# A change to a kernel

A Trainium2 kernel in Tile. Each change is traced through the code before it is run; then its result is given, and at the end why.

## The reference

~~~python
import jax, jax.numpy as jnp
from jax import lax
import numpy as np
D_MODEL = 1024
BATCH = 1
SEQ = 256
DEPTH = 2
MIX_WIDTH = D_MODEL
POOL_WIDTH = MIX_WIDTH // 2
POOL_WINDOWS = (2, 4, 8, 16)
N_POOL_GROUPS = len(POOL_WINDOWS)
POOL_GROUP = POOL_WIDTH // N_POOL_GROUPS
ATTN_WIDTH = MIX_WIDTH - POOL_WIDTH
HEAD_DIM = 64
N_HEADS = ATTN_WIDTH // HEAD_DIM
N_KV_HEADS = 2
GQA_GROUP = N_HEADS // N_KV_HEADS
WINDOW = 128
BLOCK = 128
Q_OFF = POOL_WIDTH
K_OFF = Q_OFF + N_HEADS * HEAD_DIM
V_OFF = K_OFF + N_KV_HEADS * HEAD_DIM
IN_WIDTH = V_OFF + N_KV_HEADS * HEAD_DIM
N_KEYS = 128
N_EXPERTS = N_KEYS * N_KEYS
PEER_HEADS = 8
PEER_TOPK = 16
D_KEY = 256
D_HALF = D_KEY // 2
PEER_CHUNK = 128
RMS_EPS = 1e-6
N_MOD = 6
kernel_name = "hybrid_pool_swa_peer_adaln_trunk"
def rms_norm(x, g):
    xf = x.astype(jnp.float32)
    y = xf * lax.rsqrt(jnp.mean(xf * xf, axis=-1, keepdims=True) + RMS_EPS)
    return (y * g.astype(jnp.float32)).astype(x.dtype)
def alibi_slopes(n_heads):
    return jnp.exp2(-8.0 * jnp.arange(1, n_heads + 1, dtype=jnp.float32) / n_heads)
def multiscale_pool(p, pool_w, pool_scale):
    B, S, _ = p.shape
    pg = p.reshape(B, S, N_POOL_GROUPS, POOL_GROUP)
    cs = jnp.cumsum(pg.astype(jnp.float32), axis=1)
    pos1 = jnp.arange(1, S + 1, dtype=jnp.float32)
    means = []
    for g, w in enumerate(POOL_WINDOWS):
        cg = cs[:, :, g]
        lag = jnp.pad(cg, ((0, 0), (w, 0), (0, 0)))[:, :S]
        means.append((cg - lag) / jnp.minimum(pos1, float(w))[None, :, None])
    pooled = jnp.stack(means, axis=2).astype(p.dtype) - pg
    mixed = jnp.einsum('bsgc,gcd->bsgd', pooled, pool_w)
    return mixed.reshape(B, S, POOL_WIDTH) * pool_scale
def band_blocks(t, nb):
    B = t.shape[0]
    tb = t.reshape(B, nb, BLOCK, N_KV_HEADS, HEAD_DIM)
    prev = jnp.pad(tb, ((0, 0), (1, 0), (0, 0), (0, 0), (0, 0)))[:, :nb]
    return jnp.concatenate([prev, tb], axis=2)
def sliding_window_attention(q, k, v, sinks):
    B, S = q.shape[:2]
    nb = S // BLOCK
    qb = q.reshape(B, nb, BLOCK, N_KV_HEADS, GQA_GROUP, HEAD_DIM)
    kb = band_blocks(k, nb)
    vb = band_blocks(v, nb)
    scores = jnp.einsum('bnqkgd,bnskd->bnkgqs', qb, kb,
                        preferred_element_type=jnp.float32) * (HEAD_DIM ** -0.5)
    qi = jnp.arange(BLOCK)[:, None]
    sj = jnp.arange(2 * BLOCK)[None, :]
    dist = qi + BLOCK - sj
    band_ok = (dist >= 0) & (dist < WINDOW)
    blk = jnp.arange(nb)[:, None, None]
    valid = band_ok[None] & ((blk > 0) | (sj[None] >= BLOCK))
    slopes = alibi_slopes(N_HEADS).reshape(N_KV_HEADS, GQA_GROUP)
    bias = -slopes[:, :, None, None] * dist.astype(jnp.float32)
    scores = jnp.where(valid[None, :, None, None], scores + bias[None, None], -jnp.inf)
    sink = sinks.astype(jnp.float32).reshape(N_KV_HEADS, GQA_GROUP)[None, None, :, :, None, None]
    sink = jnp.broadcast_to(sink, scores.shape[:-1] + (1,))
    probs = jax.nn.softmax(jnp.concatenate([scores, sink], axis=-1), axis=-1)[..., :-1]
    out = jnp.einsum('bnkgqs,bnskd->bnqkgd', probs.astype(v.dtype), vb)
    return out.reshape(B, S, N_HEADS * HEAD_DIM)
def peer_ffn(h, wq, subkeys, u, v):
    B, S, D = h.shape
    T = B * S
    hf = h.reshape(T, D)
    q = (hf @ wq).reshape(T, PEER_HEADS, 2, D_HALF)
    s = jnp.einsum('thpd,pnd->thpn', q, subkeys, preferred_element_type=jnp.float32)
    top_s, top_i = lax.top_k(s, PEER_TOPK)
    cand = top_s[:, :, 0, :, None] + top_s[:, :, 1, None, :]
    best_s, best_j = lax.top_k(cand.reshape(T, PEER_HEADS, PEER_TOPK * PEER_TOPK), PEER_TOPK)
    i1 = jnp.take_along_axis(top_i[:, :, 0], best_j // PEER_TOPK, axis=-1)
    i2 = jnp.take_along_axis(top_i[:, :, 1], best_j % PEER_TOPK, axis=-1)
    expert = (i1 * N_KEYS + i2).reshape(T, PEER_HEADS * PEER_TOPK)
    gate = jax.nn.softmax(best_s, axis=-1).reshape(T, PEER_HEADS * PEER_TOPK).astype(h.dtype)
    nc = T // PEER_CHUNK
    def expert_block(args):
        hc, ec, gc = args
        uc = jnp.take(u, ec, axis=0)
        a = jnp.einsum('cd,ced->ce', hc, uc)
        act = jax.nn.gelu(a, approximate=False) * gc
        vc = jnp.take(v, ec, axis=0)
        return jnp.einsum('ce,ced->cd', act, vc)
    out = lax.map(expert_block, (hf.reshape(nc, PEER_CHUNK, D),
                                 expert.reshape(nc, PEER_CHUNK, -1),
                                 gate.reshape(nc, PEER_CHUNK, -1)))
    return out.reshape(B, S, D)
def setup_inputs(seed: int = 0) -> dict:
    key = jax.random.key(seed)
    ks = jax.random.split(key, 20)
    f32 = jnp.float32
    nrm = lambda k, shape, s: jax.random.normal(k, shape, f32) * s
    return {
        "x": nrm(ks[0], (BATCH, SEQ, D_MODEL), 1.0),
        "c": nrm(ks[1], (BATCH, D_MODEL), 1.0),
        "w_ada": nrm(ks[2], (DEPTH, D_MODEL, N_MOD * D_MODEL), 0.5 * D_MODEL ** -0.5),
        "b_ada": nrm(ks[3], (DEPTH, N_MOD * D_MODEL), 0.02),
        "norm1_g": 1.0 + nrm(ks[4], (DEPTH, D_MODEL), 0.05),
        "norm2_g": 1.0 + nrm(ks[5], (DEPTH, D_MODEL), 0.05),
        "w_in": nrm(ks[6], (DEPTH, D_MODEL, IN_WIDTH), D_MODEL ** -0.5),
        "pool_w": nrm(ks[7], (DEPTH, N_POOL_GROUPS, POOL_GROUP, POOL_GROUP), POOL_GROUP ** -0.5),
        "pool_scale": 1.0 + nrm(ks[8], (DEPTH, POOL_WIDTH), 0.1),
        "q_norm_g": 1.0 + nrm(ks[9], (DEPTH, HEAD_DIM), 0.05),
        "k_norm_g": 1.0 + nrm(ks[10], (DEPTH, HEAD_DIM), 0.05),
        "attn_sinks": nrm(ks[11], (DEPTH, N_HEADS), 0.5),
        "mix_norm_g": 1.0 + nrm(ks[12], (DEPTH, MIX_WIDTH), 0.05),
        "w_out": nrm(ks[13], (DEPTH, MIX_WIDTH, D_MODEL), MIX_WIDTH ** -0.5),
        "peer_wq": nrm(ks[14], (DEPTH, D_MODEL, PEER_HEADS * D_KEY), D_MODEL ** -0.5),
        "peer_subkeys": nrm(ks[15], (DEPTH, 2, N_KEYS, D_HALF), D_HALF ** -0.5),
        "peer_u": nrm(ks[16], (DEPTH, N_EXPERTS, D_MODEL), D_MODEL ** -0.5),
        "peer_v": nrm(ks[17], (DEPTH, N_EXPERTS, D_MODEL), PEER_HEADS ** -0.5),
    }
def reference(x, c, w_ada, b_ada, norm1_g, norm2_g, w_in, pool_w, pool_scale, q_norm_g,
              k_norm_g, attn_sinks, mix_norm_g, w_out, peer_wq, peer_subkeys, peer_u, peer_v):
    B, S, D = x.shape
    cond = jax.nn.silu(c)
    for l in range(DEPTH):
        mod = (cond @ w_ada[l] + b_ada[l])[:, None, :]
        sh1, sc1, g1, sh2, sc2, g2 = jnp.split(mod, N_MOD, axis=-1)
        h = rms_norm(x, norm1_g[l]) * (1.0 + sc1) + sh1
        proj = h @ w_in[l]
        p = proj[..., :Q_OFF]
        q = proj[..., Q_OFF:K_OFF].reshape(B, S, N_HEADS, HEAD_DIM)
        k = proj[..., K_OFF:V_OFF].reshape(B, S, N_KV_HEADS, HEAD_DIM)
        v = proj[..., V_OFF:].reshape(B, S, N_KV_HEADS, HEAD_DIM)
        q = rms_norm(q, q_norm_g[l])
        k = rms_norm(k, k_norm_g[l])
        pool_out = multiscale_pool(p, pool_w[l], pool_scale[l])
        attn_out = sliding_window_attention(q, k, v, attn_sinks[l])
        y = jnp.concatenate([pool_out, attn_out], axis=-1).reshape(B, S, 2, MIX_WIDTH // 2)
        y = rms_norm(y, jnp.ones((MIX_WIDTH // 2,), jnp.float32)).reshape(B, S, MIX_WIDTH) * mix_norm_g[l]
        x = x + g1 * (y @ w_out[l])
        h2 = rms_norm(x, norm2_g[l]) * (1.0 + sc2) + sh2
        x = x + g2 * peer_ffn(h2, peer_wq[l], peer_subkeys[l], peer_u[l], peer_v[l])
    return x
_drawn_inputs = setup_inputs
def setup_inputs(seed=0):
    import zlib
    import numpy as np
    out = dict(_drawn_inputs(seed))
    spreads = {}
    factors = {'norm2_g': 3.08, 'q_norm_g': 5.081, 'k_norm_g': 5.027, 'attn_sinks': 8.0}
    for name, (base, spread) in spreads.items():
        noise = np.random.default_rng([zlib.crc32(name.encode()), seed]).standard_normal(out[name].shape)
        drawn = base * np.exp(spread * noise) if base else spread * noise
        out[name] = __import__('jax').numpy.asarray(drawn.astype(out[name].dtype))
    for name, factor in factors.items():
        out[name] = (out[name] * factor).astype(out[name].dtype)
    return out
~~~

## The kernel

This version passes the check below. Parts that the changes do not touch are left out, as marked.

~~~python
from contextlib import ExitStack
import concourse.bass as bass
import concourse.tile as tile
from concourse import mybir
from concourse._compat import with_exitstack
F32 = mybir.dt.float32
F16 = mybir.dt.float16
I32 = mybir.dt.int32
U16 = mybir.dt.uint16
AF = mybir.ActivationFunctionType
ALU = mybir.AluOpType
AX = mybir.AxisListType
L = 2
D = 1024
T = 256
P = 128
H = 8
EPS = 1e-6
WS = 256.0
# ... lines 20 to 27 stand in the diff
        self.ap, self.at, self.hi = ap, lo, hi
    def f(self, n, dt=F32):
        w = n if dt in (F32, I32) else (n + 1) // 2
        w = (w + 7) // 8 * 8
        assert self.at + w <= self.hi, (self.at, w, self.hi)
        r = self.ap[:, self.at:self.at + w]
        self.at += w
        if dt != F32:
            r = r.bitcast(dt)
        return r[:, :n]
class Stream:
    def __init__(self, nc, items, raw, hl, ahead_dma, ahead_conv):
# ... lines 40 to 51 stand in the diff
        self.nc.scalar.activation(hi, r, AF.Copy, scale=scale)
# ... lines 53 to 59 stand in the diff
            if scale is not None:
                hi = self.hl.tile([P, 1024], F16, name="hit", tag="hi")
                lo = self.hl.tile([P, 1024], F16, name="lot", tag="lo")
                r = self.rt.pop(i)
                hi, lo = hi[:, :r.shape[1]], lo[:, :r.shape[1]]
                self.split(r, scale, hi, lo)
                self.ct[i] = (hi, lo)
            self.ncv += 1
    def get(self, kind):
        i = self.at
        assert self.items[i][2] == kind, (self.items[i][2], kind)
        self._dma(i + self.ad)
# ... lines 72 to 77 stand in the diff
def trunk(ctx, tc, ins, out):
    nc = tc.nc
    act_e, dve, pe = nc.scalar, nc.vector, nc.tensor
    const = ctx.enter_context(tc.tile_pool(name="const", bufs=1))
    raw = ctx.enter_context(tc.tile_pool(name="raw", bufs=5))
    hl = ctx.enter_context(tc.tile_pool(name="hl", bufs=5))
    oh = ctx.enter_context(tc.tile_pool(name="oh", bufs=2))
    small = ctx.enter_context(tc.tile_pool(name="small", bufs=2))
    ps = ctx.enter_context(tc.tile_pool(name="ps", bufs=2, space=bass.MemoryType.PSUM))
    def pmm():
        return ps.tile([P, 512], F32, name="mm", tag="mm", bufs=2)
    def pacc():
        return ps.tile([P, 512], F32, name="acc", tag="acc", bufs=4)
    def pg():
        return ps.tile([P, 512], F32, name="g", tag="g", bufs=2)
    act = const.tile([P, P * T], F32, name="act")
# ... lines 94 to 100 stand in the diff
    cst = const.tile([P, 256], F32, name="cst")
    ident, blk1 = cst[:, :128], cst[:, 128:256]
    id16 = const.tile([P, 128], F16, name="id16")
    iot = const.tile([P, 128, 2], F16, name="iot")
    iot16 = const.tile([P, 16], F16, name="iot16")
# ... lines 106 to 123 stand in the diff
    def spread(main, bg, lo, hi):
        o = list(main[:lo])
        n = hi - lo
        for i in range(n):
            o += bg[i * len(bg) // n:(i + 1) * len(bg) // n]
            o.append(main[lo + i])
        return o + list(main[hi:])
    SH1, SC1, G1, SH2, SC2, G2 = range(6)
# ... lines 132 to 169 stand in the diff
        o = mod[:, l, SLOT[c], j0:j0 + n]
        dve.tensor_tensor(out=o, in0=src, in1=cols[:, l, c * 8 + j0:c * 8 + j0 + n], op=ALU.add)
# ... lines 172 to 203 stand in the diff
        brow = load_brow(l, c)
        g = dst[c]
# ... lines 206 to 212 stand in the diff
    def load_brow(l, c):
        brow = raw.tile([P, D], F32, name="brow", tag="raw")
        nc.gpsimd.dma_start(brow[0:1, :], ins["brow"][l, 0 if c == G1 else 1])
        return brow
    def mm_u(pt, w, hi, lo):
        wh, wl = (a.rearrange("p (k c) -> p k c", k=8) for a in w)
        n = 0
        for k in range(8):
# ... lines 221 to 281 stand in the diff
        pw = a.f(512)
# ... lines 283 to 295 stand in the diff
        sq = a.f(5 * T).rearrange("p (c t) -> p c t", c=5)
        kraw, kT, vT, vt = a.f(T), a.f(T), a.f(T), a.f(T)
        qT = a.f(4 * T).rearrange("p (c t) -> p c t", c=4)
        A = a.f(256).rearrange("p (t k d) -> p t k d", t=2, k=2)
        rqk = a.f(20)
        y = a.f(2 * D).rearrange("p (t d) -> p t d", t=2)
        PT = [sq[:, 0:4].rearrange("p c t -> p (c t)").rearrange("p (j q) -> p j q", q=128),
              a.f(16 * 128).rearrange("p (j q) -> p j q", q=128)]
        S = [a.f(H * (128 + 128 * n)).rearrange("p (h s) -> p h s", h=H) for n in range(2)]
        mx = [a.f(8) for _ in range(2)]
        den = [a.f(8) for _ in range(2)]
        esk = [a.f(8) for _ in range(2)]
# ... lines 308 to 350 stand in the diff
            else:
                mm_u(pt, pre.pop(0), hhi, hlo)
            return pt
        qss = pg()
        def sums(c):
            for tt in range(2):
                pe.matmul(qss[:, tt * 10 + c * 2:tt * 10 + c * 2 + 2], lhsT=sq[:, c, tt * 128:tt * 128 + 128],
                          rhs=blk1[:, 0:128:64], start=True, stop=True)
# ... lines 359 to 371 stand in the diff
            [P, 2, 2, 64]))
        pt = pg()
        for tt in range(2):
            pe.matmul(pt[:, tt * 128:tt * 128 + 128], lhsT=A[:, tt].rearrange("p k d -> p (k d)"), rhs=ident,
                      start=True, stop=True)
        dve.tensor_tensor(out=kT, in0=kraw, in1=pt[:, :T], op=ALU.mult)
        pt = pg()
        for tt in range(2):
            pe.transpose(pt[:, tt * 128:tt * 128 + 128], vT[:, tt * 128:tt * 128 + 128], ident)
        act_e.copy(vt, pt[:, :T])
        def scores(n):
            w = 128 + 128 * n
            for hp in range(4):
                pt = pacc()
                for hh in range(2):
                    h = hp * 2 + hh
                    j, c = h // 4, h % 4
                    rows = slice(j * 64, j * 64 + 64)
                    pe.matmul(pt[:, hh * 256:hh * 256 + w], lhsT=qT[rows, c, n * 128:n * 128 + 128],
                              rhs=kT[rows, 0:w], start=True, stop=True)
                for hh in range(2):
                    h = hp * 2 + hh
                    i = n * 10 + (1 + h % 4) * 2 + h // 4
# ... lines 395 to 407 stand in the diff
        def apply(n):
            m = 1 + n
            for q4 in range(2 * m):
                pt = pg()
                for e in range(4):
# ... lines 413 to 419 stand in the diff
                for s in range(m):
                    pe.matmul(o[:, h * 64:h * 64 + 64], lhsT=PT[n][:, h * m + s],
                              rhs=vt[:, s * 128 + j * 64:s * 128 + j * 64 + 64], start=s == 0,
                              stop=s == m - 1)
            dve.tensor_tensor(out=y[:, n, 512:1024].rearrange("p (h d) -> p h d", h=H),
                              in0=o.rearrange("p (h d) -> p h d", h=H),
# ... lines 426 to 498 stand in the diff
        nc.gpsimd.dma_start(skt, ins["skt"][l])
        sc = [a.f(16 * 128).rearrange("p (j n) -> p j n", j=16) for _ in range(2)]
        qj = [a.f(T) for _ in range(3)]
        tmp = [a.f(128) for _ in range(2)]
        V = [a.f(256).rearrange("p (j r) -> p j r", j=16) for _ in range(2)]
        I = [a.f(256, U16).rearrange("p (j r) -> p j r", j=16) for _ in range(2)]
        def top16(vals, idx, src, t):
            dve.max(vals[:, 0:8], src)
# ... lines 507 to 510 left out
        def picks():
# ... lines 512 to 546 left out
            s4, s2 = m.bitcast(I32), ja.bitcast(I32)
# ... lines 548 to 568 left out
            for tt in range(2):
# ... lines 570 to 585 left out
                ts = slice(tt * 128, tt * 128 + 128)
# ... lines 587 to 642 left out
        for ip_ in range(64):
# ... lines 644 to 650 left out
            act_e.activation(act[:, ip_ * 512:(ip_ + 1) * 512], pt, AF.Gelu, scale=1.0 / WS)
            if ip_ < 32:
                while done < 10 + (NPICK - 10) * (ip_ + 1) // 31 and done < NPICK:
                    next(pick)
                    done += 1
            else:
                next(gate)
        grow2 = act[:, PRE:PRE + 1024]
# ... lines 659 to 671 stand in the diff
                slot = (i // 2) % 4
# ... lines 673 to 696 stand in the diff
    f = {k: np.asarray(v) for k, v in inputs.items()}
    c = np.ascontiguousarray
    def u_like(w):
        n = w.shape[2] // 128
        return c(w.reshape(L, 8, 128, n, 128).transpose(0, 3, 2, 1, 4).reshape(L, n, 128, 1024))
    def colform(b):
        return b.reshape(L, -1, 128).transpose(2, 0, 1)
# ... lines 704 to 721 stand in the diff
    r["v"] = c(f["peer_v"].reshape(L, 128, 128, 1024).transpose(0, 2, 1, 3))
    r["cols"] = c(np.concatenate(
        [colform(f["b_ada"]), colform(f["norm1_g"]), colform(f["norm2_g"]), colform(f["mix_norm_g"]),
         colform(np.tile(f["q_norm_g"], (1, 2))), colform(np.tile(f["k_norm_g"], (1, 2)))], axis=2))
    b = f["b_ada"].reshape(L, 6, 1, 1024)
    r["brow"] = c(b[:, [2, 5]])
    r["pw"] = c(f["pool_w"].transpose(0, 2, 1, 3).reshape(L, 128, 512))
# ... lines 729 to 739 left out
    band = np.zeros((128, 4, 3, 128), f32)
    for g in range(4):
        win = 2 << g
# ... lines 743 to 748 left out
def kernel(**inputs):
# ... lines 750 to 755 left out
    for name in _INS:
        a = laid[name]
        arrays[f"in_{name}_dram"] = a
        args[name] = nc.dram_tensor(f"in_{name}_dram", a.shape, mybir.dt.from_np(a.dtype),
                                    kind="ExternalInput").ap()
# ... lines 761 to 765 left out
~~~

## The check

Each version is built for the chip and then run in the instruction-level simulator with its race detector on. The run must end, and the outputs must be finite and agree with the reference within bounds. A version can fail by a data race, a semaphore race, a deadlock, NaN or inf, wrong values, a read of memory that it has not written, or a refusal by the build. The simulator fills memory that was never written with NaN and refuses most reads of bytes that still belong to an earlier tile. Tile gives a tile its slot at its first write; tiles of one tag take their slots in the order in which the code first writes them, while other ready work may be reordered; a deadlock over slots is found when the kernel is built.

## Change 1, to the kernel above

~~~diff
--- before.py
+++ after.py
@@ -20,8 +20,9 @@
 VS = 16.0
 GS = 16.0
 NEG = -3.0e38
+NTAIL = 5
 NCOL = 74
-_INS = ["x", "cc", "adac", "adar", "win0", "win", "wout", "wq", "u", "v", "cols", "brow", "pw", "psc",
+_INS = ["x", "cc", "adar", "win", "wout", "wq", "u", "v", "cols", "brow", "pw", "psc",
         "snk", "skt", "msk", "band", "cst", "iota", "ident16"]
 class Arena:
     def __init__(self, ap, lo, hi):
@@ -40,12 +41,14 @@
         self.nc, self.items, self.raw, self.hl = nc, items, raw, hl
         self.ad, self.ac = ahead_dma, ahead_conv
         self.nd = self.ncv = self.at = 0
+        self.limit = len(items)
+        self.dma_ins = []
         self.rt, self.ct = {}, {}
     def _dma(self, upto):
         while self.nd <= min(upto, len(self.items) - 1):
             t = self.raw.tile([P, 1024], F32, name="rawt", tag="raw")
             t = t[:, :self.items[self.nd][0].shape[1]]
-            self.nc.sync.dma_start(t, self.items[self.nd][0])
+            self.dma_ins.append(self.nc.sync.dma_start(t, self.items[self.nd][0]).ins)
             self.rt[self.nd] = t
             self.nd += 1
     def split(self, r, scale, hi, lo):
@@ -53,7 +56,7 @@
         self.nc.vector.scalar_tensor_tensor(lo, in0=r, scalar=scale, in1=hi, op0=ALU.mult,
                                             op1=ALU.subtract)
     def _conv(self, upto):
-        while self.ncv <= min(upto, len(self.items) - 1):
+        while self.ncv <= min(upto, self.limit, len(self.items) - 1):
             i = self.ncv
             self._dma(i)
             scale = self.items[i][1]
@@ -72,6 +75,9 @@
         self._conv(i + self.ac)
         self.at += 1
         return self.ct.pop(i) if self.items[i][1] is not None else self.rt.pop(i)
+    def advance(self, ahead=None):
+        self.limit = len(self.items)
+        self._conv(self.at + (self.ac if ahead is None else ahead))
     def kind(self):
         return self.items[self.at][2] if self.at < len(self.items) else None
 @with_exitstack
@@ -94,7 +100,8 @@
     act3 = act.rearrange("p (i t) -> p i t", t=T)
     HALF = P * T // 2
     PRE = 10 * 1024
-    FREE = PRE + 2048
+    FREE = PRE + 2560
+    junk = act[:, PRE + 2048:PRE + 2304].bitcast(F16)
     x_sb = const.tile([P, 2, D], F32, name="x_sb")
     hbuf = const.tile([P, 2, 8, T], F16, name="hbuf")
     hhi, hlo = hbuf[:, 0], hbuf[:, 1]
@@ -106,18 +113,20 @@
     ones = const.tile([P, 128], F32, name="ones")
     cols = const.tile([P, L, NCOL], F32, name="cols")
     cc = const.tile([P, 8], F32, name="cc")
+    eps = const.tile([P, 1], F32, name="eps")
     cond = const.tile([P, 8], F32, name="cond")
     mod = const.tile([P, L, 4, 8], F32, name="mod")
     grow1 = const.tile([P, D], F32, name="grow1")
     acc_a = const.tile([P, D], F32, name="acc_a")
     pk = const.tile([P, 4, T], F16, name="pk")
-    nc.gpsimd.dma_start(cc, ins["cc"])
-    nc.gpsimd.dma_start(x_sb, ins["x"])
+    nc.sync.dma_start(cc, ins["cc"])
+    nc.sync.dma_start(x_sb, ins["x"])
     nc.gpsimd.dma_start(cst, ins["cst"])
     nc.gpsimd.dma_start(cols, ins["cols"])
     nc.gpsimd.dma_start(id16, ins["ident16"])
     nc.gpsimd.dma_start(iot, ins["iota"])
     dve.memset(ones, 1.0)
+    dve.memset(eps, EPS)
     dve.tensor_copy(iot16, iot[:, 0:16, 0])
     def conv_items(a, n, s, kind):
         return [(a[j], s, kind) for j in range(n)]
@@ -132,38 +141,43 @@
     def ada_rows(l, c):
         return conv_items(ins["adar"][l, c], 8, None, ("row", l, c))
     items = []
-    for k in range(8):
-        items += [(ins["adac"][0, k], None, "c0"), (ins["adac"][1, k], None, "c0"), (ins["win0"][k], WS, "w0")]
-    items += conv_items(ins["win"], 4, WS, "w")
-    items += ada_rows(0, G1)
-    items += conv_items(ins["wout"][0], 8, WS, "w")
-    for k in range(8):
-        items += [(ins["adac"][2, k], None, "c0"), (ins["adac"][3, k], None, "c0")]
+    items += ada_rows(0, SC1) + ada_rows(0, SH1)
+    items += conv_items(ins["win"][0], 10, WS, "w")
+    wout_end = [0, 0]
+    vend = [0, 0]
+    items += ada_rows(0, G1) + conv_items(ins["wout"][0], 8, None, "pre") + ada_rows(0, SC2) + ada_rows(0, SH2)
     for l in range(L):
         if l == 1:
+            wout_end[1] = len(items) + 7
             items += conv_items(ins["wout"][1], 8, WS, "w")
         items += conv_items(ins["wq"][l], 16, WS, "w")
         uu = conv_items(ins["u"][l], 128, WS, "u")
         vv = conv_items(ins["v"][l], 128, VS, "v")
         if l == 0:
-            uu = spread(uu, ada_rows(1, SC1) + ada_rows(1, SH1) + ada_rows(1, SC2), 8, 62)
-            pre = conv_items(ins["win"][4:], 10, None, "pre")
+            uu = spread(uu, ada_rows(1, SC1) + ada_rows(1, SH1) + ada_rows(1, SC2), 8, 126)
+            pre = conv_items(ins["win"][1], 10, None, "pre")
             vv = spread(vv, ada_rows(0, G2) + ada_rows(1, G1) + ada_rows(1, SH2) + pre, 66, 126)
         else:
             vv = spread(vv, ada_rows(1, G2), 66, 126)
         items += uu + vv
+        vend[l] = len(items) - 1
     st = Stream(nc, items, raw, hl, 9, 3)
+    last = {}
+    def held(fn):
+        with tc.issue_after(last["act"]), tc.issue_after(last["dve"]):
+            fn()
     def rsqrt(out_ap, ss_ap, scale, n):
-        v = small.tile([P, 24], F32, name="rs_v")[:, :n]
-        t = small.tile([P, 24], F32, name="rs_t")[:, :n]
+        v, t, y = (small.tile([P, 24], F32, name=nm, bufs=3)[:, :n] for nm in ("rs_v", "rs_t", "rs_y"))
+        act_e.activation(y, ss_ap, AF.Ln, scale=scale, bias=eps)
         dve.tensor_scalar(v, ss_ap, scale, EPS, op0=ALU.mult, op1=ALU.add)
-        dve.tensor_scalar(out_ap.bitcast(I32), v.bitcast(I32), -0.5, 1597463007.0, op0=ALU.mult,
-                          op1=ALU.add)
-        for _ in range(3):
-            dve.tensor_tensor(out=t, in0=out_ap, in1=out_ap, op=ALU.mult)
-            dve.scalar_tensor_tensor(t, in0=t, scalar=-0.5, in1=v, op0=ALU.mult, op1=ALU.mult)
-            dve.scalar_tensor_tensor(out_ap, in0=t, scalar=1.5, in1=out_ap, op0=ALU.add, op1=ALU.mult)
-    act_e.activation(cond, cc, AF.Silu)
+        last["act"] = act_e.activation(y, y, AF.Exp, scale=-0.5).ins
+        dve.tensor_tensor(out=t, in0=y, in1=y, op=ALU.mult)
+        dve.scalar_tensor_tensor(t, in0=t, scalar=-0.5, in1=v, op0=ALU.mult, op1=ALU.mult)
+        dve.scalar_tensor_tensor(out_ap, in0=t, scalar=1.5, in1=y, op0=ALU.add, op1=ALU.mult)
+    tabs = [act_e.activation(cond, cc, AF.Silu)]
+    def load_exp_tables():
+        with tc.issue_after(tabs[-1].ins):
+            act_e.preload_act_table_set("natural_log_exp_and_others")
     SLOT = {SC1: 0, SH1: 1, SC2: 2, SH2: 3}
     GAIN = {SC1: 48, SC2: 56}
     def mod_finish(l, c, src, j0, n):
@@ -172,32 +186,25 @@
         if c in GAIN:
             dve.scalar_tensor_tensor(o, in0=o, scalar=1.0, in1=cols[:, l, GAIN[c] + j0:GAIN[c] + j0 + n],
                                      op0=ALU.add, op1=ALU.mult)
-    def ada_col_pair(cs, k):
-        pt = pg()
-        for n, c in enumerate(cs):
-            w = st.get("c0").rearrange("p (k c) -> p k c", k=8)
-            for kk in range(8):
-                pe.matmul(pt[:, n:n + 1], lhsT=w[:, kk], rhs=cond[:, kk:kk + 1], start=kk == 0, stop=kk == 7)
-        for n, c in enumerate(cs):
-            mod_finish(0, c, pt[:, n:n + 1], k, 1)
     ada_at = {}
-    def ada_step(psum, dst=None):
+    def ada_step(psum, dst=None, eng=None, acc=None):
+        eng = eng or dve
+        acc = acc_a if acc is None else acc
         kind = st.kind()
         _, l, c = kind
+        wt = st.get(kind)
         k = ada_at.get((l, c), 0)
-        wt = st.get(kind)
         ada_at[(l, c)] = k + 1
         if k == 0:
-            dve.tensor_scalar_mul(acc_a, wt, cond[:, 0:1])
+            dve.tensor_scalar_mul(acc, wt, cond[:, 0:1])
         else:
-            dve.scalar_tensor_tensor(acc_a, in0=wt, scalar=cond[:, k:k + 1], in1=acc_a, op0=ALU.mult,
-                                     op1=ALU.add)
+            eng.scalar_tensor_tensor(acc, in0=wt, scalar=cond[:, k:k + 1], in1=acc, op0=ALU.mult, op1=ALU.add)
         if k < 7:
             return
         if c in SLOT:
             pt = psum()
             for j in range(8):
-                pe.matmul(pt[:, j:j + 1], lhsT=acc_a[:, j * 128:(j + 1) * 128], rhs=ones[:, 0:1], start=True,
+                pe.matmul(pt[:, j:j + 1], lhsT=acc[:, j * 128:(j + 1) * 128], rhs=ones[:, 0:1], start=True,
                           stop=True)
             mod_finish(l, c, pt[:, 0:8], 0, 8)
             return
@@ -206,7 +213,7 @@
         for h in range(2):
             pt = psum()
             s = slice(h * 512, (h + 1) * 512)
-            pe.matmul(pt, lhsT=ones, rhs=acc_a[:, s], start=True, stop=False)
+            pe.matmul(pt, lhsT=ones, rhs=acc[:, s], start=True, stop=False)
             pe.matmul(pt, lhsT=ones[0:1, :], rhs=brow[0:1, s], start=False, stop=True)
             act_e.activation(g[:, s], pt, AF.Copy, scale=GROW[c])
     GROW = {G1: 1.0 / WS, G2: 1.0 / (VS * GS)}
@@ -221,61 +228,56 @@
             for a, b in ((wh, hi), (wh, lo), (wl, hi)):
                 pe.matmul(pt, lhsT=a[:, k], rhs=b[:, k], start=n == 0, stop=n == 23)
                 n += 1
-    def mm_v(accs, w, ahi, alo, first, last):
+    def mm_v(acc, w, ahi, alo, first, last):
         wh, wl = w
-        for tt in range(2):
-            ts = slice(tt * 128, tt * 128 + 128)
-            for n, (a, b) in enumerate(((ahi, wh), (ahi, wl), (alo, wh))):
-                for h in range(2):
-                    pe.matmul(accs[tt][h], lhsT=a[:, ts], rhs=b[:, h * 512:(h + 1) * 512],
-                              start=first and n == 0, stop=last and n == 2)
-    def residual(accs, grow, tmp, junk, ss):
-        for tt in range(2):
+        for n, (a, b) in enumerate(((ahi, wh), (ahi, wl), (alo, wh))):
             for h in range(2):
-                s = slice(h * 512, (h + 1) * 512)
-                dve.tensor_tensor(out=tmp[h], in0=accs[tt][h], in1=grow[:, s], op=ALU.mult)
-                dve.tensor_tensor(out=x_sb[:, tt, s], in0=x_sb[:, tt, s], in1=tmp[h], op=ALU.add)
-                if ss is None:
-                    nc.sync.dma_start(out[tt * 128:(tt + 1) * 128, s], x_sb[:, tt, s])
-                else:
-                    act_e.activation(junk, x_sb[:, tt, s], AF.Square,
-                                     accum_out=ss[:, tt * 2 + h:tt * 2 + h + 1])
-    def diag(a, r, n):
-        o = [a.f(128) for _ in range(n)]
-        for i in range(n):
-            dve.tensor_scalar_mul(o[i], ident, r[:, i:i + 1])
-        return o
-    def x_diag(a, ss):
-        r = a.f(2)
-        s2 = a.f(2)
-        dve.tensor_tensor(out=s2, in0=ss[:, 0:4:2], in1=ss[:, 1:4:2], op=ALU.add)
-        rsqrt(r, s2, 1.0 / D, 2)
-        return diag(a, r, 2)
-    def scaled_T(src, dg, ks, use):
-        for n, k0 in enumerate(ks):
-            pt = pmm() if n % 2 else pg()
-            for kk in range(2):
-                k = k0 + kk
-                for tt in range(2):
-                    pe.matmul(pt[:, kk * 256 + tt * 128:kk * 256 + tt * 128 + 128],
-                              lhsT=src[:, tt, k * 128:(k + 1) * 128], rhs=dg[tt], start=True, stop=True)
-            use(k0, pt)
+                pe.matmul(acc[h], lhsT=a, rhs=b[:, h * 512:(h + 1) * 512], start=first and n == 0,
+                          stop=last and n == 2)
+    def residual(acc, grow, tmp, tt):
+        for h in range(2):
+            s = slice(h * 512, (h + 1) * 512)
+            dve.tensor_tensor(out=tmp[h], in0=acc[h], in1=grow[:, s], op=ALU.mult)
+            dve.tensor_tensor(out=x_sb[:, tt, s], in0=x_sb[:, tt, s], in1=tmp[h], op=ALU.add)
     def split_h(f, k0):
         f3 = f.rearrange("p (k t) -> p k t", t=T)
         n = f3.shape[1]
         dve.tensor_copy(hhi[:, k0:k0 + n], f3)
         dve.tensor_tensor(out=hlo[:, k0:k0 + n], in0=f3, in1=hhi[:, k0:k0 + n], op=ALU.subtract)
-    def norm_to_h(a, hf, ss, gcol, scol):
-        dg = x_diag(a, ss)
-        def use(k0, pt):
-            f = hf[k0 // 2 % 2]
-            for kk in range(2):
-                act_e.activation(f[:, kk * 256:(kk + 1) * 256], pt[:, kk * 256:(kk + 1) * 256],
-                                 AF.Identity, scale=gcol[:, k0 + kk:k0 + kk + 1],
-                                 bias=scol[:, k0 + kk:k0 + kk + 1])
-            split_h(f, k0)
-        scaled_T(x_sb, dg, (0, 2, 4, 6), use)
-    def mixer(l, ss):
+    def transposes(pts, src, r, ks, tt):
+        dg = act[:, PRE + 2304 + tt * 128:PRE + 2304 + tt * 128 + 128]
+        last["dve"] = dve.tensor_scalar_mul(dg, ident, r).ins
+        for n, k in enumerate(ks):
+            o = (n % 2) * 256 + tt * 128
+            pe.matmul(pts[n // 2][:, o:o + 128], lhsT=src[:, tt, k * 128:(k + 1) * 128], rhs=dg, start=True,
+                      stop=True)
+    class Norm:
+        def __init__(self):
+            self.pts = [pmm(), pg(), pmm(), pg()]
+        def tile(self, tt):
+            ss, s2, r = (small.tile([P, n], F32, name=nm) for n, nm in ((2, "n_ss"), (1, "n_s2"), (1, "n_r")))
+            for h in range(2):
+                act_e.activation(junk, x_sb[:, tt, h * 512:(h + 1) * 512], AF.Square,
+                                 accum_out=ss[:, h:h + 1])
+            dve.tensor_tensor(out=s2, in0=ss[:, 0:1], in1=ss[:, 1:2], op=ALU.add)
+            rsqrt(r, s2, 1.0 / D, 1)
+            transposes(self.pts, x_sb, r, range(8), tt)
+        def finish(self, hf, gcol, scol):
+            for kp in range(4):
+                f, pt = hf[kp % 2], self.pts[kp]
+                for kk in range(2):
+                    k = kp * 2 + kk
+                    act_e.activation(f[:, kk * 256:(kk + 1) * 256], pt[:, kk * 256:(kk + 1) * 256],
+                                     AF.Identity, scale=gcol[:, k:k + 1], bias=scol[:, k:k + 1])
+                split_h(f, kp * 2)
+    pre = []
+    def take_pre(n):
+        for _ in range(n):
+            o = len(pre) * 1024
+            h2 = act[:, o:o + 1024].bitcast(F16)
+            pre.append((h2[:, :1024], h2[:, 1024:]))
+            st.split(st.get("pre"), WS, *pre[-1])
+    def mixer(l, norm):
         a = Arena(act, FREE, P * T)
         tmp = [act[:, PRE + 1024 + h * 512:PRE + 1536 + h * 512] for h in range(2)]
         msk = a.f(H * 256).rearrange("p (h s) -> p h s", h=H)
@@ -283,13 +285,14 @@
         psc = a.f(512)
         snk = a.f(8)
         band = a.f(4 * 3 * 128).rearrange("p (g b t) -> p g b t", g=4, b=3)
-        junk = a.f(512, F16)
-        nc.gpsimd.dma_start(pw, ins["pw"][l])
-        nc.gpsimd.dma_start(snk, ins["snk"][l])
-        nc.gpsimd.dma_start(msk, ins["msk"])
-        nc.gpsimd.dma_start(band, ins["band"])
-        nc.gpsimd.dma_start(psc, ins["psc"][l])
-        act_e.preload_act_table_set("exp_and_others")
+        nsnk = a.f(8)
+        def small_loads():
+            nc.sync.dma_start(pw, ins["pw"][l])
+            nc.sync.dma_start(snk, ins["snk"][l])
+            nc.sync.dma_start(msk, ins["msk"])
+            nc.sync.dma_start(band, ins["band"])
+            nc.sync.dma_start(psc, ins["psc"][l])
+            dve.tensor_scalar_mul(nsnk, snk, -1.0)
         gk = a.f(1)
         dve.tensor_tensor(out=gk, in0=cols[:, l, 72:73], in1=cols[:, l, 73:74], op=ALU.mult)
         dve.tensor_scalar_mul(gk, gk, 0.125 / WS)
@@ -308,43 +311,22 @@
         pT = a.f(4 * T).rearrange("p (g t) -> p g t", g=4)
         z = [a.f(512) for _ in range(2)]
         yss = [a.f(2) for _ in range(2)]
-        yr = [a.f(2) for _ in range(2)]
         hf = [a.f(512) for _ in range(2)]
-        chunks = {}
         if l == 0:
-            a0 = Arena(act, 0, PRE)
-            for tt in range(2):
-                for h in range(2):
-                    act_e.activation(junk, x_sb[:, tt, h * 512:(h + 1) * 512], AF.Square,
-                                     accum_out=ss[:, tt * 2 + h:tt * 2 + h + 1])
-            dg = x_diag(a0, ss)
-            xnT = a0.f(8 * T).rearrange("p (k t) -> p k t", k=8)
-            scaled_T(x_sb, dg, (0, 2, 4, 6), lambda k0, pt: act_e.copy(
-                xnT[:, k0:k0 + 2].rearrange("p k t -> p (k t)"), pt))
-            fk = [a0.f(T) for _ in range(2)]
-            accs = [pacc()[:, :T] for _ in range(4)] + [pmm()[:, :T] for _ in range(2)]
-            ada_col_pair((SC1, SH1), 0)
-            for k in range(8):
-                wh, wl = st.get("w0")
-                f = fk[k % 2]
-                dve.tensor_scalar(f, xnT[:, k], mod[:, 0, 0, k:k + 1], mod[:, 0, 1, k:k + 1], op0=ALU.mult,
-                                  op1=ALU.add)
-                act_e.copy(hhi[:, k], f)
-                dve.tensor_tensor(out=hlo[:, k], in0=f, in1=hhi[:, k], op=ALU.subtract)
-                if k < 7:
-                    ada_col_pair((SC1, SH1), k + 1)
-                for j in range(6):
-                    o = accs[j]
-                    js = slice(j * 128, j * 128 + 128)
-                    for n, (wa, ha) in enumerate(((wh, hhi), (wh, hlo), (wl, hhi))):
-                        pe.matmul(o, lhsT=wa[:, js], rhs=ha[:, k], start=k == 0 and n == 0,
-                                  stop=k == 7 and n == 2)
-            chunks = dict(zip(("k", "q0", "q1", "q2", "q3", "v"), accs))
+            norm = Norm()
+            for tt in range(2):
+                norm.tile(tt)
+            st.limit = 16
+            for _ in range(16):
+                ada_step(pacc)
+            st._dma(25)
+            with tc.issue_after(st.dma_ins[25]):
+                small_loads()
         else:
-            norm_to_h(a, hf, ss, mod[:, l, 0], mod[:, l, 1])
+            small_loads()
+        norm.finish(hf, mod[:, l, 0], mod[:, l, 1])
+        st.advance()
         def chunk(name):
-            if name in chunks:
-                return chunks[name]
             pt = pmm()[:, :T]
             if l == 0:
                 mm_u(pt, st.get("w"), hhi, hlo)
@@ -359,13 +341,16 @@
         pt = chunk("k")
         act_e.activation(sq[:, 0], pt, AF.Square, scale=1.0 / WS)
         act_e.activation(kraw, pt, AF.Copy, scale=gk)
+        pt = chunk("v")
+        act_e.activation(vT, pt, AF.Copy, scale=1.0 / WS)
+        sums(0)
         for c in range(4):
             pt = chunk(f"q{c}")
             act_e.activation(sq[:, 1 + c], pt, AF.Square, scale=1.0 / WS)
             dve.tensor_scalar_mul(qT[:, c], pt, 1.0 / WS)
-            sums(c)
-        pt = chunk("v")
-        act_e.activation(vT, pt, AF.Copy, scale=1.0 / WS)
+            if c:
+                sums(c)
+        pp = {0: chunk("p0")}
         sums(4)
         rsqrt(rqk, qss[:, 0:20], 1.0 / 64, 20)
         dve.tensor_copy(A, rqk.rearrange("p (t c) -> p t c", t=2)[:, :, 0:2].unsqueeze(3).to_broadcast(
@@ -395,13 +380,15 @@
                     dve.scalar_tensor_tensor(S[n][:, h], in0=pt[:, hh * 256:hh * 256 + w],
                                              scalar=rqk[:, i:i + 1], in1=msk[:, h, 256 - w:256],
                                              op0=ALU.mult, op1=ALU.add)
-            dve.tensor_reduce(out=mx[n], in_=S[n], axis=AX.X, op=ALU.max)
-            dve.tensor_tensor(out=mx[n], in0=mx[n], in1=snk, op=ALU.max)
-            dve.tensor_tensor(out=esk[n], in0=snk, in1=mx[n], op=ALU.subtract)
-            dve.tensor_scalar_mul(mx[n], mx[n], -1.0)
-            for h in range(H):
-                act_e.activation(S[n][:, h], S[n][:, h], AF.Exp, bias=mx[n][:, h:h + 1],
-                                 accum_out=den[n][:, h:h + 1])
+                if hp % 2:
+                    hs = slice(hp * 2 - 2, hp * 2 + 2)
+                    dve.tensor_reduce(out=mx[n][:, hs], in_=S[n][:, hs], axis=AX.X, op=ALU.max)
+                    dve.scalar_tensor_tensor(mx[n][:, hs], in0=mx[n][:, hs], scalar=-1.0, in1=nsnk[:, hs],
+                                             op0=ALU.mult, op1=ALU.min)
+                    for h in range(hp * 2 - 2, hp * 2 + 2):
+                        act_e.activation(S[n][:, h], S[n][:, h], AF.Exp, bias=mx[n][:, h:h + 1],
+                                         accum_out=den[n][:, h:h + 1])
+            dve.tensor_tensor(out=esk[n], in0=snk, in1=mx[n], op=ALU.add)
             act_e.activation(esk[n], esk[n], AF.Exp)
             dve.tensor_tensor(out=den[n], in0=den[n], in1=esk[n], op=ALU.add)
             dve.reciprocal(den[n], den[n])
@@ -413,7 +400,11 @@
                     jj = q4 * 4 + e
                     h, s = jj // m, jj % m
                     pe.transpose(pt[:, e * 128:e * 128 + 128], S[n][:, h, s * 128:s * 128 + 128], ident)
-                act_e.copy(PT[n][:, q4 * 4:q4 * 4 + 4].rearrange("p j q -> p (j q)"), pt)
+                dst = PT[n][:, q4 * 4:q4 * 4 + 4].rearrange("p j q -> p (j q)")
+                if q4 == 1:
+                    act_e.copy(dst, pt)
+                else:
+                    dve.tensor_copy(dst, pt)
             o = pg()
             for h in range(H):
                 j = h // 4
@@ -426,73 +417,83 @@
                               in1=den[n].unsqueeze(2).to_broadcast([P, H, 64]), op=ALU.mult)
             act_e.activation(junk, y[:, n, 512:1024], AF.Square, accum_out=yss[1][:, n:n + 1])
         def pool_chunk(g):
-            pt = chunk(f"p{g}")
+            pt = pp[g] if g in pp else chunk(f"p{g}")
             act_e.activation(pT[:, g], pt, AF.Copy, scale=1.0 / WS)
         scores(0)
         pool_chunk(0)
+        pool_chunk(1)
         scores(1)
-        pool_chunk(1)
+        pool_chunk(2)
         apply(0)
-        pool_chunk(2)
+        pool_chunk(3)
+        def y_half(h):
+            pts = [pmm(), pg()]
+            ks = range(4 * h, 4 * h + 4)
+            for tt in range(2):
+                r = small.tile([P, 1], F32, name="y_r")
+                rsqrt(r, yss[h][:, tt:tt + 1], 1.0 / 512, 1)
+                transposes(pts, y, r, ks, tt)
+            for n in range(2):
+                f = hf[n]
+                for kk in range(2):
+                    k = 4 * h + 2 * n + kk
+                    act_e.activation(f[:, kk * 256:(kk + 1) * 256], pts[n][:, kk * 256:(kk + 1) * 256], AF.Copy,
+                                     scale=cols[:, l, 64 + k:65 + k])
+                split_h(f, 4 * h + 2 * n)
+        with tc.high_priority():
+            for tt in range(2):
+                pt = pacc()
+                for g in range(4):
+                    pe.matmul(pt[:, g * 128:g * 128 + 128], lhsT=pT[:, g, tt * 128:tt * 128 + 128],
+                              rhs=pw[:, g * 128:g * 128 + 128], start=True, stop=True)
+                if tt:
+                    act_e.copy(z[tt], pt)
+                else:
+                    dve.tensor_copy(z[tt], pt)
+            for tt in range(2):
+                pt = pacc()
+                for g in range(4):
+                    gs = slice(g * 128, g * 128 + 128)
+                    if tt == 0:
+                        pe.matmul(pt[:, gs], lhsT=band[:, g, 0], rhs=z[0][:, gs], start=True, stop=True)
+                    else:
+                        pe.matmul(pt[:, gs], lhsT=band[:, g, 1], rhs=z[0][:, gs], start=True, stop=False)
+                        pe.matmul(pt[:, gs], lhsT=band[:, g, 2], rhs=z[1][:, gs], start=False, stop=True)
+                dve.tensor_tensor(out=y[:, tt, 0:512], in0=pt, in1=psc, op=ALU.mult)
+                act_e.activation(junk, y[:, tt, 0:512], AF.Square, accum_out=yss[0][:, tt:tt + 1])
+            y_half(0)
         apply(1)
-        pool_chunk(3)
+        y_half(1)
+        if l == 0:
+            accg, acch = act[:, PRE - 2048:PRE - 1024], act[:, PRE - 1024:PRE]
+            for _ in range(8):
+                ada_step(pmm, {G1: grow1}, dve, accg)
+            take_pre(8)
+            for _ in range(8):
+                ada_step(pmm)
+            for _ in range(8):
+                ada_step(pmm, None, dve, acch)
+        accs = [[pacc() for _ in range(2)] for _ in range(2)]
+        tok = [slice(0, 128), slice(128, 256)]
+        for k in range(4):
+            w = pre.pop(0) if l == 0 else st.get("w")
+            for tt in range(2):
+                mm_v(accs[tt], w, hhi[:, k, tok[tt]], hlo[:, k, tok[tt]], k == 0, False)
+        if l == 0:
+            ws = [pre.pop(0) for _ in range(4)]
+            st.limit = st.at - 1
+        else:
+            st.limit = wout_end[l]
+            ws = [st.get("w") for _ in range(4)]
+        norm = Norm()
         for tt in range(2):
-            pt = pacc()
-            for g in range(4):
-                pe.matmul(pt[:, g * 128:g * 128 + 128], lhsT=pT[:, g, tt * 128:tt * 128 + 128],
-                          rhs=pw[:, g * 128:g * 128 + 128], start=True, stop=True)
-            act_e.copy(z[tt], pt)
-        for tt in range(2):
-            pt = pacc()
-            for g in range(4):
-                gs = slice(g * 128, g * 128 + 128)
-                if tt == 0:
-                    pe.matmul(pt[:, gs], lhsT=band[:, g, 0], rhs=z[0][:, gs], start=True, stop=True)
-                else:
-                    pe.matmul(pt[:, gs], lhsT=band[:, g, 1], rhs=z[0][:, gs], start=True, stop=False)
-                    pe.matmul(pt[:, gs], lhsT=band[:, g, 2], rhs=z[1][:, gs], start=False, stop=True)
-            dve.tensor_tensor(out=y[:, tt, 0:512], in0=pt, in1=psc, op=ALU.mult)
-            act_e.activation(junk, y[:, tt, 0:512], AF.Square, accum_out=yss[0][:, tt:tt + 1])
-        def y_half(h):
-            rsqrt(yr[h], yss[h], 1.0 / 512, 2)
-            dg = diag(a, yr[h], 2)
-            def use(k0, pt):
-                f = hf[k0 // 2 % 2]
-                for kk in range(2):
-                    act_e.activation(f[:, kk * 256:(kk + 1) * 256], pt[:, kk * 256:(kk + 1) * 256], AF.Copy,
-                                     scale=cols[:, l, 64 + k0 + kk:65 + k0 + kk])
-                split_h(f, k0)
-            scaled_T(y, dg, (4 * h, 4 * h + 2), use)
-        y_half(0)
-        if l == 0:
-            gps = [pmm(), pg()]
-            brow = load_brow(0, G1)
-            condb = Arena(act, 0, PRE).f(8 * 128).rearrange("p (k c) -> p k c", k=8)
-            dve.tensor_copy(condb, cond.unsqueeze(2).to_broadcast([P, 8, 128]))
-            for k in range(8):
-                w = st.get(("row", 0, G1))
-                for h in range(2):
-                    pe.matmul(gps[h], lhsT=condb[:, k], rhs=w[:, h * 512:(h + 1) * 512], start=k == 0, stop=False)
-            for h in range(2):
-                s = slice(h * 512, (h + 1) * 512)
-                pe.matmul(gps[h], lhsT=ones[0:1, :], rhs=brow[0:1, s], start=False, stop=True)
-                act_e.activation(grow1[:, s], gps[h], AF.Copy, scale=GROW[G1])
-        accs = [[pacc() for _ in range(2)] for _ in range(2)]
-        for k in range(4):
-            mm_v(accs, st.get("w"), hhi[:, k], hlo[:, k], k == 0, False)
-        y_half(1)
-        for k in range(4, 8):
-            mm_v(accs, st.get("w"), hhi[:, k], hlo[:, k], False, k == 7)
-        if l == 0:
-            for k in range(8):
-                ada_col_pair((SC2, SH2), k)
-        a = Arena(act, FREE, P * T)
-        ss = a.f(4)
-        junk = a.f(512, F16)
-        residual(accs, grow1, tmp, junk, ss)
-        hf = [a.f(512) for _ in range(2)]
-        norm_to_h(a, hf, ss, mod[:, l, 2], mod[:, l, 3])
-    pre = []
+            for k in range(4, 8):
+                mm_v(accs[tt], ws[k - 4], hhi[:, k, tok[tt]], hlo[:, k, tok[tt]], False, k == 7)
+            residual(accs[tt], grow1, tmp, tt)
+            norm.tile(tt)
+        held(lambda: st.advance(0))
+        norm.finish(hf, mod[:, l, 2], mod[:, l, 3])
+        held(st.advance)
     def peer(l):
         a = Arena(act, HALF, P * T)
         skt = a.f(256).rearrange("p (s n) -> p s n", s=2)
@@ -659,13 +660,11 @@
         tmp = [act[:, PRE + 1024 + h * 512:PRE + 1536 + h * 512] for h in range(2)]
         accs = [[pacc() for _ in range(2)] for _ in range(2)]
         hb = hbuf.rearrange("p a k t -> p (a k t)")
+        tail = []
         for i in range(128):
             while st.kind() != "v":
                 if st.kind() == "pre":
-                    o = len(pre) * 1024
-                    h2 = act[:, o:o + 1024].bitcast(F16)
-                    pre.append((h2[:, :1024], h2[:, 1024:]))
-                    st.split(st.get("pre"), WS, *pre[-1])
+                    take_pre(1)
                 else:
                     ada_step(pmm, {G1: grow1, G2: grow2})
             if i % 2 == 0:
@@ -673,24 +672,41 @@
                 ahi = hb[:, slot * 1024:slot * 1024 + 512]
                 alo = hb[:, slot * 1024 + 512:slot * 1024 + 1024]
                 src = act[:, i * T:(i + 2) * T]
-                act_e.activation(ahi, src, AF.Copy)
+                tabs.append(act_e.activation(ahi, src, AF.Copy))
                 dve.tensor_tensor(out=alo, in0=src, in1=ahi, op=ALU.subtract)
-            b = i % 2
-            mm_v(accs, st.get("v"), ahi[:, b * T:(b + 1) * T], alo[:, b * T:(b + 1) * T], i == 0, i == 127)
-            if i < 64 and b == 1:
+            st.limit = min(st.limit, vend[l])
+            w = st.get("v")
+            def mm(tt, i=i, w=w, ahi=ahi, alo=alo):
+                s = slice(i % 2 * T + tt * 128, i % 2 * T + tt * 128 + 128)
+                mm_v(accs[tt], w, ahi[:, s], alo[:, s], i == 0, i == 127)
+            if i < 128 - NTAIL:
+                mm(0)
+                mm(1)
+            else:
+                tail.append(mm)
+            if i < 64 and i % 2:
                 next(gate)
         assert next(gate, 0) == 0 and next(pick, 0) == 0
-        ss = None
-        junk = None
+        norm = None
         if l + 1 < L:
-            ss = small.tile([P, 4], F32, name="ss")
-            junk = acc_a[:, 0:256].bitcast(F16)
-        residual(accs, grow2, tmp, junk, ss)
-        return ss
-    ss = small.tile([P, 4], F32, name="ss")
+            load_exp_tables()
+            norm = Norm()
+        for tt in range(2):
+            for mm in tail:
+                mm(tt)
+            residual(accs[tt], grow2, tmp, tt)
+            if norm is None:
+                for h in range(2):
+                    s = slice(h * 512, (h + 1) * 512)
+                    nc.sync.dma_start(out[tt * 128:(tt + 1) * 128, s], x_sb[:, tt, s])
+            else:
+                norm.tile(tt)
+        return norm
+    norm = None
+    load_exp_tables()
     for l in range(L):
-        mixer(l, ss)
-        ss = peer(l)
+        mixer(l, norm)
+        norm = peer(l)
     assert st.kind() is None
 def layout(inputs):
     import numpy as np
@@ -704,18 +720,13 @@
     r = {}
     r["x"] = c(f["x"].reshape(2, 128, D).transpose(1, 0, 2))
     r["cc"] = c(f["c"].reshape(8, 128).T)
-    w5 = f["w_ada"].reshape(L, 8, 128, 6, 1024)
-    r["adar"] = c(w5.transpose(0, 3, 1, 2, 4))
-    chunk_cols = f["w_ada"][0].reshape(8, 128, 6, 8, 128)[:, :, [1, 0, 4, 3]]
-    r["adac"] = c(chunk_cols.transpose(2, 3, 1, 0, 4).reshape(4, 8, 128, 1024))
+    r["adar"] = c(f["w_ada"].reshape(L, 8, 128, 6, 1024).transpose(0, 3, 1, 2, 4))
     order = [np.arange(1024, 1152)]
     for q in range(4):
         order += [np.arange(512 + q * 64, 576 + q * 64), np.arange(512 + (q + 4) * 64, 576 + (q + 4) * 64)]
     order += [np.arange(1152, 1280), np.arange(512)]
     w_in = f["w_in"][:, :, np.concatenate(order)]
-    r["win0"] = c(w_in[0, :, :768].reshape(8, 128, 768))
-    wu = u_like(w_in)
-    r["win"] = c(np.concatenate([wu[0, 6:], wu[1]]))
+    r["win"] = u_like(w_in)
     r["wout"] = c(f["w_out"].reshape(L, 8, 128, 1024))
     r["wq"] = u_like(f["peer_wq"])
     r["u"] = c(f["peer_u"].reshape(L, 128, 128, 8, 128).transpose(0, 2, 4, 3, 1).reshape(L, 128, 128, 1024))
~~~

### Trace

1. The hunks, in diff order.
 - Constants and `_INS`: adds `NTAIL = 5`, drops `win0` and `adac`.
 - `Stream`: adds `limit`, `dma_ins` and `advance`. Tags `raw` (5 bufs) and `hi`/`lo` (5 bufs).
 - Arena base: `FREE = PRE + 2560`, `junk` at PRE+2048..2304.
 - Constants in SBUF: `eps`; `cc` and `x` load on sync.
 - `items`: layer 0 becomes rows SC1, SH1, ten `win`, G1, eight "pre" `wout`, SC2, SH2.
 - `rsqrt`: Ln/Exp plus one Newton step; table preload.
 - `ada_step`: engine and accumulator parameters.
 - `mm_v`, `residual`: one token tile per call. `transposes` and `Norm` added (tags `mm`, `g`).
 - `mixer`: small loads moved, layer-0 special projection removed, chunk calls reordered, softmax split by halves, `wout` loop restructured.
 - `peer`: the last five v blocks are deferred in `tail`.
 - `layout`: `win` becomes `u_like(w_in)`; `win0` and `adac` are gone.

2. Arena room. FREE = 10240 + 2560 = 12800, end 32768, so 19968 words. msk 2048, pw and psc 1024, snk and nsnk 16, band 1536, gk 8: 4632. sq 1280, four T buffers 1024, qT 1024, A 256, rqk 24: 8240. y 2048, PT 2048, S 3072, mx/den/esk 48: 15456. pT 1024, z 1024, yss 16, hf 1024: 18544. It fits, with 1424 words free. `dg` at PRE+2304+tt*128 ends at 12800, just below FREE, and does not meet `junk`.

3. Who writes the new names? `eps` is set by `dve.memset(eps, EPS)` before the first `rsqrt`. `nsnk` is written in `small_loads` after the `snk` load and read in `scores`. `cond` is written by Silu before `ada_step`. All are tiles or slices that Tile tracks, so each read is ordered after its write.

4. Can `small_loads` in layer 0 block? It is held behind `st.dma_ins[25]`. Item 25 takes the raw slot of item 20, a `win` block that is released by its conversion. The conversions need hl slots: those of items 16 to 20 take the five unused ones, and the later ones take slots freed by the projection matmuls. Those matmuls read `hhi`, `hlo` and weights, none of which comes from `small_loads`. The `nsnk` multiply is not ready until `snk` arrives, and ready DVE work may go ahead of it. No cycle closes here.

5. Slots of hl in the tail. With NTAIL 5, blocks 123..127 stay live: five hi tiles and five lo tiles, against bufs 5. `st.limit = min(st.limit, vend[l])` stops conversion at the last v item. `spread(..., 66, 126)` leaves main 126 and 127 at the end, so `vend` really is block 127. A sixth tile is not requested before the tail matmuls. The activations sit in four hbuf slots: pairs 122, 124 and 126 use slots 61%4=1, 2 and 3, with no overwrite.

6. Slots of hl for `wout` in layer 1. `wout_end[1] = len(items) + 7` indexes the eighth block. `ws` holds blocks 4..7, four slots. `advance(0)` converts one more into the slot of block 3, already consumed. `held(st.advance)` requests three more, released by the second token tile's matmuls, which are in code before it. It closes.

7. PSUM. `Norm` takes two `mm` and two `g`, each with bufs 2. `accs` takes the four `acc` banks. In each `Norm` bank four regions get `start=True, stop=True` matmuls, with no accumulation left open, so clearing the bits of the bank is harmless (the Trainium skill's PSUM page says that only bits, not data, are cleared). In `mixer`, `accs[tt][h]` has its own bank per group. Between k=0..3 and k=4..7 no other start falls in those banks.

8. Low part of `act`. `take_pre(8)` fills 0..8192, `accg` is 8192..9216, `acch` 9216..10240. They are disjoint. All eight are popped before `peer(0)`: four in the first loop, four into `ws`. Later ten `win` blocks fill 0..10240 at i from 66, when v reads `act` at 66*256 = 16896 and above.

9. Stream kinds. Layer 0: 16 row steps use items 0..15. Ten `chunk` calls use 16..25: k, v, q0..q3, p0, then p1..p3. Then 8 G1, 8 "pre", 8 SC2, 8 SH2. The kind assertions all hold, since every layer-0 `win` block has kind "w". The kind says nothing about which block it is.

10. Does each chunk get the block for its name? `chunk(name)` no longer looks at `name`: `pt = pmm()[:, :T]`, then `mm_u(pt, st.get("w"), ...)` for l = 0 and `pre.pop(0)` otherwise. Weights come strictly in order. `layout` builds `order = [np.arange(1024, 1152)]`, which is K; then the four q pairs from 512; then `np.arange(1152, 1280)`, which is V; then `np.arange(512)`. With `u_like`, block 0 = K, 1..4 = q0..q3, 5 = V, 6..9 = pool. Those order lines are unchanged context in the diff.

11. The call order is now `chunk("k")`, `chunk("v")`, `chunk("q0")` to `chunk("q3")`, `chunk("p0")`. Trips: k takes block 0, right. v takes block 1, which is q0. q0 takes block 2 = q1, q1 takes block 3 = q2, q2 takes block 4 = q3. q3 takes block 5 = V. p0 takes block 6, right again. The old order was k, q0..q3, v, matching the layout both in the `zip` of names and in the pops.

12. Is there a remapping later? `vT` is copied from that PSUM and transposed to `vt`, which `apply` multiplies with the probabilities. `qT[:, c]` is used by `scores` with c = h % 4 and `msk[:, h]`. Nothing undoes the shift. Layer 1 takes its ten "pre" blocks from `ins["win"][1]` in the same order, so both layers are affected. Attention uses query columns as values, and the wrong heads as queries. Everything stays finite, since the sums of squares and the softmax remain well formed, but half of the mixer output is wrong before `w_out`.

13. Other operand checks. The Ln/Exp pair reads SBUF or PSUM on ScalarE; its sources are positive sums plus `eps`. `scalar_tensor_tensor` on `mx` gives min(-max, -snk), which equals -(max of both), and `esk = snk + mx` agrees with it. The y `transposes` scale token rows as before.

14. Weighing. Slots, space, banks and written bytes all close. The mismatch of `win` block order and chunk calls is certain on every schedule, and it raises no assertion or NaN. The build and the run are forecast to finish, with outputs that miss the reference.

Verdict before the run: it gives wrong values (chance of passing: 3 in 100).

### Result

The version gave wrong values.

~~~text
output 0 (1, 256, 1024): relative error 4.953e-01 (under 2e-2 is asked for); farthest at (0, 220, 442): 3.3579859733581543 for -1.511054277420044
~~~

## Trying a fix

Steps 10 and 11 found this fault. The relative error 4.953e-01 against 2e-2, farthest at (0, 220, 442), is finite, as forecast. The repair must make `layout` emit K, V, q0 to q3, then pool; the new call order stays, and both layers are mended.

~~~diff
--- before.py
+++ after.py
@@ -722,8 +722,8 @@
     r["cc"] = c(f["c"].reshape(8, 128).T)
     r["adar"] = c(f["w_ada"].reshape(L, 8, 128, 6, 1024).transpose(0, 3, 1, 2, 4))
-    order = [np.arange(1024, 1152)]
+    order = [np.arange(1024, 1152), np.arange(1152, 1280)]
     for q in range(4):
         order += [np.arange(512 + q * 64, 576 + q * 64), np.arange(512 + (q + 4) * 64, 576 + (q + 4) * 64)]
-    order += [np.arange(1152, 1280), np.arange(512)]
+    order += [np.arange(512)]
     w_in = f["w_in"][:, :, np.concatenate(order)]
     r["win"] = u_like(w_in)
~~~

Block 0 is K, block 1 V, blocks 2 to 5 the q pairs and 6 to 9 the pool columns, which is the order of the `chunk` calls in both layers. The width stays 1280, ten blocks, and no instruction, slot or wait of the kernel moves. What remains is a numeric fault that the misplaced columns hid, such as the single Newton step of `rsqrt` or the reordered softmax; by the printed lines both agree with the reference. Chance of passing: 94 in 100.

The patched version passed the check.

The pass confirms values within the bound; the patched version was not run on a chip. The patch cures the fault: the host layout now emits V as block 1, where the second call takes it. It adds no order in the kernel and gives up no part of the change. Moving `chunk("v")` back behind the q calls would also match the old layout, but would undo that part of the change.

## Why change 1 failed

`chunk(name)` never uses its name to choose weights, so block order must equal call order. That rule comes from the code, from `st.get("w")` and `pre.pop(0)`. Before the change the same `order` lines were safe, because the calls and the `zip` of names ran k, q0 to q3, v. A chip would be harmed too, since it would multiply the same wrong columns; not run.

The trace in hindsight. The forecast was right. Steps 10 and 11 decided it, and step 12 holds: no later remapping.

Step 8 is false in "Later ten `win` blocks fill 0..10240 at i from 66". The `pre` items are numbers 24..33 of 34 background items spread over 60 places, so the first comes before v block 110 (1496 // 60 = 24, 1530 // 60 = 25). The first row step comes before block 67 (34 // 60 = 0, 68 // 60 = 1). The finding of no overlap survives.

The failing run was reported only for values, and the patched version passed with the kernel code unchanged, so neither showed a deadlock or refusal over the slots and space of steps 2 and 4 to 6. Step 4 rested partly on the scheduler letting ready work pass.

To carry over. When a change reorders calls that take weights from a stream or list in sequence, match each call's position to the block order the host layout builds. A kind tag or assertion shared by all blocks does not catch a shift.
